# A change to a kernel

A Trainium2 kernel in raw Bass for eight cores. Each change is traced through the code before it is run; then its result is given, and at the end why.

## The inputs

From the reference program:

~~~python
D_MODEL = 1024
BATCH = 8
SEQ = 2048
DEPTH = 1
HEAD_DIM = 64
ATTN_HEADS = 8
DILATION_GROUPS = ((128, 1), (512, 4), (2048, 16))
N_GROUPS = len(DILATION_GROUPS)
ATTN_WIDTH = ATTN_HEADS * HEAD_DIM
QKV_WIDTH = N_GROUPS * ATTN_WIDTH
BLOCK = 128
ROPE_THETA = 10000.0
NEG_INF = -1e30
SSM_GROUP = 16
SSM_GROUPS = 32
SSM_WIDTH = SSM_GROUP * SSM_GROUPS
SSM_STATE = 64
DT_MIN = 1e-3
DT_MAX = 1e-1
N_BRANCH = 2
IN_WIDTH = 3 * QKV_WIDTH + SSM_WIDTH + N_BRANCH * D_MODEL
D_FF = -(-(8 * D_MODEL) // (3 * 256)) * 256
DN_ALPHA = (2.0 * DEPTH) ** 0.25
DN_BETA = (8.0 * DEPTH) ** -0.25
LN_EPS = 1e-5
def setup_inputs(seed: int = 0) -> dict:
    key = jax.random.key(seed)
    ks = jax.random.split(key, 24)
    f32 = jnp.float32
    L = DEPTH
    def nrm(k, shape, scale):
        return jax.random.normal(k, shape, f32) * scale
    x = jax.random.normal(ks[0], (BATCH, SEQ, D_MODEL), f32)
    w_in = nrm(ks[1], (L, D_MODEL, IN_WIDTH), D_MODEL ** -0.5)
    b_gate = nrm(ks[2], (L, N_BRANCH, D_MODEL), 0.02)
    w_attn_br = nrm(ks[3], (L, ATTN_WIDTH, D_MODEL), ATTN_WIDTH ** -0.5)
    w_ssm_br = nrm(ks[4], (L, SSM_WIDTH, D_MODEL), SSM_WIDTH ** -0.5)
    w_out = nrm(ks[5], (L, D_MODEL, D_MODEL), DN_BETA * D_MODEL ** -0.5)
    ssm_a_re = -0.5 + nrm(ks[6], (L, SSM_GROUPS, SSM_STATE), 0.01)
    ssm_a_im = (math.pi * jnp.arange(SSM_STATE, dtype=f32))[None, None, :] + nrm(ks[7], (L, SSM_GROUPS, SSM_STATE), 0.01)
    ssm_log_dt = jax.random.uniform(ks[8], (L, SSM_GROUPS), f32, math.log(DT_MIN), math.log(DT_MAX))
    ssm_b_re = nrm(ks[9], (L, SSM_GROUPS, SSM_STATE, SSM_GROUP), (2 * SSM_GROUP) ** -0.5)
    ssm_b_im = nrm(ks[10], (L, SSM_GROUPS, SSM_STATE, SSM_GROUP), (2 * SSM_GROUP) ** -0.5)
    ssm_c_re = nrm(ks[11], (L, SSM_GROUPS, SSM_GROUP, SSM_STATE), SSM_STATE ** -0.5)
    ssm_c_im = nrm(ks[12], (L, SSM_GROUPS, SSM_GROUP, SSM_STATE), SSM_STATE ** -0.5)
    ssm_d = nrm(ks[13], (L, SSM_WIDTH), 1.0)
    w_glu = nrm(ks[14], (L, SSM_WIDTH, 2 * SSM_WIDTH), SSM_WIDTH ** -0.5)
    ln1_g = 1.0 + nrm(ks[15], (L, D_MODEL), 0.02)
    ln1_b = nrm(ks[16], (L, D_MODEL), 0.02)
    w_ff_gate = nrm(ks[17], (L, D_MODEL, D_FF), D_MODEL ** -0.5)
    w_ff_up = nrm(ks[18], (L, D_MODEL, D_FF), D_MODEL ** -0.5)
    w_ff_down = nrm(ks[19], (L, D_FF, D_MODEL), DN_BETA * D_FF ** -0.5)
    ln2_g = 1.0 + nrm(ks[20], (L, D_MODEL), 0.02)
    ln2_b = nrm(ks[21], (L, D_MODEL), 0.02)
    return {"x": x, "w_in": w_in, "b_gate": b_gate, "w_attn_br": w_attn_br,
            "w_ssm_br": w_ssm_br, "w_out": w_out, "ssm_a_re": ssm_a_re,
            "ssm_a_im": ssm_a_im, "ssm_log_dt": ssm_log_dt, "ssm_b_re": ssm_b_re,
            "ssm_b_im": ssm_b_im, "ssm_c_re": ssm_c_re, "ssm_c_im": ssm_c_im,
            "ssm_d": ssm_d, "w_glu": w_glu, "ln1_g": ln1_g, "ln1_b": ln1_b,
            "w_ff_gate": w_ff_gate, "w_ff_up": w_ff_up, "w_ff_down": w_ff_down,
            "ln2_g": ln2_g, "ln2_b": ln2_b}
~~~

## The kernel

This version passes the check below. Parts that the changes do not touch are left out, as marked.

~~~python
import math
from contextlib import ExitStack
import numpy as np
import concourse.bass as bass
import concourse.mybir as mybir
from concourse.bass_utils import run_bass_kernel_spmd
F32 = mybir.dt.float32
BF16 = mybir.dt.bfloat16
I32 = mybir.dt.int32
AF = mybir.ActivationFunctionType
ALU = mybir.AluOpType
S_LEN = 2048
D = 1024
NKT = 8
# ... lines 15 to 17 left out
DIL = (1, 4, 16)
# ... lines 19 to 22 left out
KROW = 31 * 16
# ... lines 24 to 26 left out
    half = 32
# ... lines 28 to 30 left out
    c["cosT"] = np.tile(np.cos(ang).astype(np.float32), (4, 1))
    c["sinT"] = np.tile(np.sin(ang).astype(np.float32), (4, 1))
# ... lines 33 to 38 left out
def build_program():
    nc = bass.Bass("TRN2", target_bir_lowering=False)
    def din(name, shape, dt=F32):
        return nc.dram_tensor(name, list(shape), dt, kind="ExternalInput").ap()
# ... lines 43 to 45 left out
    w_gate_d = din("w_gate", [8, 128, NKT, 2, 128])
# ... lines 47 to 54 left out
    w_glu_d = din("w_glu", [128, 4, 1024])
    w_ab_d = din("w_attn_br", [128, 4, 1024])
    w_sb_d = din("w_ssm_br", [128, 4, 1024])
    w_out_d = din("w_out", [128, 8, D])
    w_ff_d = din("w_ff", [11, 128, NKT, 2, 256])
    w_fd_d = din("w_ff_down", [128, 22, D])
# ... lines 61 to 64 left out
    gtb = nc.dram_tensor("gtb", [8, 128, NKT, 2, 128], BF16, kind="Internal").ap()
    ffb = nc.dram_tensor("ffb", [11, 128, NKT, 2, 256], BF16, kind="Internal").ap()
    brb = nc.dram_tensor("brb", [128, 20, 1024], BF16, kind="Internal").ap()
    fdb = nc.dram_tensor("fdb", [128, 22, D], BF16, kind="Internal").ap()
    kscr = nc.dram_tensor("kscr", [32, 16, KROW], BF16, kind="Internal").ap()
    def at(name, word, shape, dt):
        return nc.alloc_sbuf_tensor_at(name, list(shape), dt, offset=SBUF0 + 4 * word)
    class Arena:
        def __init__(self, word):
            self.word = word
        def take(self, name, shape, dt):
            n = 1
            for v in shape[1:]:
                n *= v
            t = at(name, self.word, shape, dt)
            self.word += n // 2 if dt == BF16 else n
            assert SBUF0 + 4 * self.word <= 229368, name
            return t
    fixed = Arena(0)
    xT = fixed.take("xT", [128, NKT, S_LEN], BF16)
    ident = fixed.take("ident", [128, 128], BF16)
    ssmc = fixed.take("ssmc", [128, SSMC_W + 6], F32)
    bgate = fixed.take("bgate", [128, 16], F32)
    RHO16 = fixed.take("RHO16", [128, 32], F32)
    TH16 = fixed.take("TH16", [128, 32], F32)
    A0 = fixed.word
    KP = ssmc[:, 0:17]
    CIDX = ssmc[:, 17:145]
    SGN = ssmc[:, 145:146]
    attnT = at("attnT", A0, [128, 4, 4, 512], BF16)
    YgT = at("YgT", A0 + 4096, [128, 4, 4, 512], BF16)
    ar = Arena(A0 + 4096)
# ... lines 97 to 141 stand in the diff
    Wab = at("Wab", A0 + 14336, [128, 4, 1024], BF16)
    Wsb = at("Wsb", A0 + 36352, [128, 4, 1024], BF16)
    Wo = at("Wo", A0 + 40448, [128, 8, 1024], BF16)
    MX = [at("MX%d" % i, A0 + o, [128, 8, 512], BF16) for i, o in enumerate((18432, 22016))]
    WG = [at("WG%d" % i, A0 + o, [128, NKT, 2, 128], BF16)
          for i, o in enumerate((9216, 10240, 11264, 38400, 39424, 20480))]
    NWG = 6
    GT = [[at("GT%d%d" % (i, b), A0 + 35328 + 512 * i + 256 * b, [128, 512], BF16) for b in range(2)] for i in range(2)]
    TM = [[at("TM%d%d" % (i, b), A0 + 33280 + 1024 * i + 512 * b, [128, 512], F32) for b in range(2)] for i in range(2)]
    LN1 = at("LN1", A0 + 24064, [128, 2, D], F32)
    HT1 = [at("HT1%d" % i, A0 + 26112 + 1024 * i, [128, D], F32) for i in range(4)]
# ... lines 153 to 166 left out
    PSALL = es.enter_context(nc.psum_tensor("ps", [128, 8, 512], F32))
    PS = [PSALL[:, i, :] for i in range(8)]
    def sem(name):
        return es.enter_context(nc.semaphore(name))
    def sems(name, n):
        return [sem("%s%d" % (name, i)) for i in range(n)]
    d_ident, d_ssmc, d_rope = sem("d_ident"), sem("d_ssmc"), sem("d_rope")
    d_xin = sems("d_xin", 8)
    d_wqkv = sems("d_wqkv", 2)
    d_wu, d_prm = sem("d_wu"), sem("d_prm")
    d_w1s, d_wds, d_uls, d_ks, d_es = sems("d_w1s", 2), sems("d_wds", 2), sems("d_uls", 4), sem("d_ks"), sems("d_es", 2)
# ... lines 178 to 184 stand in the diff
    g_vones = sem("g_vones")
    p_proj, v_rmul, v_q, g_q = sem("p_proj"), sem("v_rmul"), sem("v_q"), sem("g_q")
    p_v, a_vev = sem("p_v"), sem("a_vev")
    p_qk, a_exp, g_sel, p_pv, v_acc = sem("p_qk"), sem("a_exp"), sem("g_sel"), sem("p_pv"), sem("v_acc")
    a_nln, a_nexp, v_norm = sem("a_nln"), sem("a_nexp"), sem("v_norm")
    v_gen, a_gen = sem("v_gen"), sem("a_gen")
    p_u, a_uev, p_ul, a_ul = sem("p_u"), sem("a_uev"), sem("p_ul"), sem("a_ul")
    g_zero, p_w1, a_w1, p_km, a_km, a_wd = (sem("g_zero"), sem("p_w1"), sem("a_w1"),
                                                    sem("p_km"), sem("a_km"), sem("a_wd"))
    a_ec, g_hp0 = sem("a_ec"), sem("g_hp0")
    p_bu, a_sw, p_y, a_gel, p_yt = sem("p_bu"), sem("a_sw"), sem("p_y"), sem("a_gel"), sem("p_yt")
    p_glu, a_glu, v_ys = sem("p_glu"), sem("a_glu"), sem("v_ys")
    p_gate, a_gate, p_ba, p_bs, v_ma, v_ms, g_mx = (sem("p_gate"), sem("a_gate"), sem("p_ba"), sem("p_bs"),
                                                    sem("v_ma"), sem("v_ms"), sem("g_mx"))
    p_wo, v_res, v_st, a_sq, v_nb, a_ln, v_lg, g_lb = (sem("p_wo"), sem("v_res"), sem("v_st"), sem("a_sq"),
                                                       sem("v_nb"), sem("a_ln"), sem("v_lg"), sem("g_lb"))
    a_hb, p_ht, v_ht = sem("a_hb"), sem("p_ht"), sem("v_ht")
    p_ff, a_sg, v_at, p_dn = sem("p_ff"), sem("a_sg"), sem("v_at"), sem("p_dn")
    x_tiles = x_d.rearrange("(j p) d -> j p d", p=128)
    o_tiles = out_d.rearrange("(j p) d -> j p d", p=128)
    def key_blocks(it, blk):
        nb = S_LEN // (128 * DIL[it % 3])
        return ([blk - 1] if blk % nb else []) + [blk]
    n_masks = {}
    count = 0
    for it in range(6):
# ... lines 211 to 216 stand in the diff
    def chunks(t, n):
        return t.rearrange("p (k c) -> p k c", k=n)
    V = {}
    def dve_program(e):
        dve_prepare(e)
# ... lines 222 to 283 stand in the diff
        return ins.then_inc(v_gen, 1)
    def own(e):
        if k[0]:
            e.wait_ge(v_gen, k[0])
# ... lines 288 to 312 left out
    def dve_prepare(e):
# ... lines 314 to 323 left out
        kb = KP.rearrange("p (o k) -> p o k", o=1).to_broadcast([128, 32, 17])
# ... lines 325 to 391 left out
    def phases(e, q, step):
        ec = ECB[q % 2]
        if step == 0:
            if q >= 2:
                e.wait_ge(d_es[q % 2], 16)
            tt(e, ec[:, 1, :].rearrange("p (g c) -> p g c", g=8),
               CIDX.rearrange("p (o c) -> p o c", o=1).to_broadcast([128, 8, 128]),
               over_cols(TH16[:, 8 * q:8 * q + 8], 128), ALU.mult)
        elif step == 1:
            cp(e, ec[:, 0, :].bitcast(I32), ec[:, 1, :])
        elif step == 2:
            cp(e, ec[:, 0, :], ec[:, 0, :].bitcast(I32))
        else:
            tt(e, ec[:, 1, :], ec[:, 1, :], ec[:, 0, :], ALU.subtract)
            magnitude(e, ec[:, 0, :], ec[:, 1, :])
            V["turn", q] = k[0]
    def states_scan(e, q):
        ec, es2 = EQ[q % 2][:, 0, :], EQ[q % 2][:, 1, :]
# ... lines 410 to 426 left out
    def states_out(e, q):
        ec, es2 = EQ[q % 2][:, 0, :], EQ[q % 2][:, 1, :]
# ... lines 429 to 431 left out
        if q:
            e.wait_ge(p_y, 4 * q)
        tt(e, HP[:, :, 1:128], BM1[:].rearrange("p (g c) -> p g c", g=8)[:, :, 0:127],
           BM2[:].rearrange("p (g c) -> p g c", g=8)[:, :, 0:127], ALU.subtract)
        V["hp", q] = k[0]
    def y_out(e, q):
        for hb in range(2):
            e.wait_ge(p_yt, 2 * q + hb + 1)
            cp(e, YgT[:, :, q, :].rearrange("p a (c t) -> p a c t", t=16)[:, :, :, 8 * hb:8 * hb + 8],
               PS[6 + hb].bitcast(BF16).rearrange("p (t a c) -> p a c t", t=8, a=4))
# ... lines 442 to 448 stand in the diff
            states_out(e, q)
# ... lines 450 to 452 left out
    def ln_stats(e, c):
        for i in range(4):
            j = 4 * c + i
            for nh in range(2):
                hsl = slice(nh * 512, (nh + 1) * 512)
# ... lines 458 to 537 left out
    def dve_ffn(e):
        for qt in range(4):
# ... lines 540 to 555 left out
            for jj in range(4):
                j = qt * 4 + jj
                pre = PRE[j % 2]
                for nh in range(2):
# ... lines 560 to 568 left out
                    e.scalar_tensor_tensor(out=pre[:, hsl], in0=XJ[j % 2][:, hsl], scalar=ALPHA, in1=PS[4 + nh],
                                           op0=ALU.mult, op1=ALU.add).then_inc(v_res, 1)
                e.wait_ge(v_res, 32 + 2 * j + 2)
                dve_norm(e, j, pre, ST[j % 2])
# ... lines 573 to 644 stand in the diff
                               lhsT=block_cols(xT[:, kt, :], d, bp * 2 + sub), rhs=WB[it % 2][:, kt, 512:768],
                               start=(kt == 0), stop=(kt == NKT - 1))
        ins.then_inc(p_v, 1)
    def pe_prepare(e):
        def transpose_x(j):
# ... lines 650 to 653 left out
            for kt in range(NKT):
                ins = e.transpose(pst[:, kt * 128:(kt + 1) * 128], xin[j % 8][:, kt * 128:(kt + 1) * 128], ident[:])
            ins.then_inc(p_xt, 1)
        def maps(q):
            e.wait_ge(v_gen, V["ls", q])
# ... lines 659 to 676 left out
        def chunk_inputs(q):
            e.wait_ge(a_uev, 16)
            for hb in range(2):
# ... lines 680 to 682 left out
                for i in range(8):
                    g8, mh = divmod(8 * hb + i, 2)
                    src = U_sb[:, 8 * q + g8, mh * 8:(mh + 1) * 8, :].rearrange("p s h -> p (s h)")
# ... lines 686 to 697 left out
        for bp in range(8):
# ... lines 699 to 714 left out
    def pe_scan(e):
        def chunk_states(q):
# ... lines 717 to 722 left out
            for g8 in range(8):
# ... lines 724 to 729 left out
                for half in range(2):
                    for mh in range(2):
                        ins = e.matmul(PS[2 + g8 // 4][64 * half:64 * half + 64, csl],
                                       lhsT=w[:, mh * 128 + 64 * (1 - half):mh * 128 + 64 * (1 - half) + 64],
                                       rhs=u[:, mh * 128:(mh + 1) * 128], start=(mh == 0), stop=(mh == 1),
                                       tile_position=(0, 64 * half))
# ... lines 736 to 767 left out
    def pe_mix(e):
        def mixing(tc):
            csl = slice(tc * 512, (tc + 1) * 512)
            if tc == 0:
                e.wait_ge(d_wbr, 16)
                e.wait_ge(v_gen, V["yg", 3])
            for f in range(4):
                n = tc * 4 + f
                for which in range(2):
                    if f >= 2:
                        e.wait_ge(v_ys if which == 0 else a_glu, n - 1)
                    elif tc:
                        e.wait_ge(v_ma if which == 0 else v_ms, tc * 8 - 1 + f)
                    col = (f + 4 * which) * 128
                    for kt in range(4):
                        ins = e.matmul(PS[2 * (f % 2) + which], lhsT=Wglu[:, kt, col:col + 128], rhs=YgT[:, tc, kt, :],
                                       start=(kt == 0), stop=(kt == 3))
# ... lines 785 to 791 stand in the diff
                    if 2 * n + br >= 2:
                        e.wait_ge(a_gate, 2 * n + br - 1)
                    for kt in range(NKT):
                        ins = e.matmul(PS[4 + br], lhsT=WG[n % NWG][:, kt, br, :], rhs=xT[:, kt, csl],
                                       start=(kt == 0), stop=(kt == NKT - 1))
                    ins.then_inc(p_gate, 1)
# ... lines 798 to 845 left out
    def pe_ffn(e):
        e.wait_ge(v_ms, 32)
        for qt in range(4):
            if qt != 2 and qt != 3:
                e.wait_ge(v_ht, 4 * qt + 4)
            for f in range(22):
                n = qt * 22 + f
                kk = n // 2
# ... lines 854 to 880 left out
                    ins.then_inc(p_dn, 1)
# ... lines 882 to 926 stand in the diff
            e.wait_ge(p_xt, j + 1)
            e.activation(out=xT[:, :, j * 128:(j + 1) * 128], in_=chunks(PS[6 + j % 2].bitcast(BF16), NKT),
                         func=AF.Copy).then_inc(a_xev, 1)
        def go(out, in_, func, scale=1.0, bias=0.0):
            e.activation(out=out, in_=in_, func=func, scale=scale, bias=bias).then_inc(a_gen, 1)
        def maps_out(q):
            for hb in range(2):
                e.wait_ge(p_w1, 2 * q + hb + 1)
                if q >= 2 and hb == 0:
                    e.wait_ge(d_w1s[q % 2], 16)
                e.activation(out=W1B[q % 2][:, hb * 1024:(hb + 1) * 1024], in_=PS[2 + hb].bitcast(BF16),
                             func=AF.Copy).then_inc(a_w1, 1)
            e.wait_ge(v_gen, V["xr", q])
            if q >= 2:
                e.wait_ge(d_wds[q % 2], 16)
# ... lines 942 to 968 left out
        for bp in range(8):
# ... lines 970 to 1059 left out
    def pool_program(e):
        e.dma_start(out=ident[:], in_=ident_d).then_inc(d_ident, 16)
        def load_x(j):
            if j >= 8:
                e.wait_ge(p_xt, j - 7)
            e.dma_start(out=xin[j % 8][:], in_=x_tiles[j]).then_inc(d_xin[j % 8], 16)
        def load_qkv(it):
            if it == 1:
                e.wait_ge(p_u, 16)
                e.wait_ge(p_km, 4)
# ... lines 1070 to 1075 stand in the diff
        e.memset(X1[:], 0.0).then_inc(g_zero, 1)
        e.memset(KSB[:], 0.0).then_inc(g_zero, 1)
# ... lines 1078 to 1117 stand in the diff
        e.dma_start(out=XJ[j % 2][:], in_=x_tiles[j]).then_inc(d_xj[j % 2], 16)
    def ln_shift(e, c, i):
        j = 4 * c + i
        e.wait_ge(v_lg, j + 1)
        e.tensor_tensor(out=HT1[i][:], in0=HT1[i][:], in1=LN1[:, 1, :], op=ALU.add).then_inc(g_lb, 1)
# ... lines 1123 to 1130 stand in the diff
                e.wait_ge(v_ms, n + 1)
                if tc >= 2 and dt == 0:
                    e.wait_ge(p_wo, 8 * (tc - 1))
                e.tensor_tensor(out=MX[tc % 2][:, dt, :], in0=TM[n % 2][0][:], in1=TM[n % 2][1][:],
# ... lines 1135 to 1141 stand in the diff
                for j in range(4 * tc - 2, 4 * tc + 2):
                    load_x_rows(e, j)
# ... lines 1144 to 1149 left out
    def pool_ffn(e):
        for j in range(16):
            e.wait_ge(v_lg, 17 + j)
            e.tensor_tensor(out=PRE[j % 2][:], in0=PRE[j % 2][:], in1=LN2[:, 1, :], op=ALU.add).then_inc(g_lb, 1)
            e.wait_ge(g_lb, 17 + j)
            e.dma_start(out=o_tiles[j], in_=PRE[j % 2][:]).then_inc(d_out[j % 2], 16)
    def sp_program(e):
# ... lines 1157 to 1193 left out
        for q in range(4):
            e.wait_ge(a_ec, 2 * q + 2)
            e.dma_start(out=escr[q], in_=ECB[q % 2][:]).then_inc(d_es[q % 2], 16)
        for i in range(2):
            e.wait_ge(d_w1s[i], 32)
            e.wait_ge(d_wds[i], 32)
            e.wait_ge(d_es[i], 32)
        for i in range(4):
            e.wait_ge(d_uls[i], 32)
        e.wait_ge(d_kx, 64 * 16)
        for q in range(4):
# ... lines 1205 to 1231 stand in the diff
                e.wait_ge(p_ff, 4 * (kk - NWS + 1))
            e.dma_start(out=WF[kk % NWS][:], in_=ffb[kk % 11]).then_inc(d_wf[kk % NWS], 16)
        def load_h_rows(j):
            e.wait_ge(v_res, 32 + 2 * (j - 1) if j >= 2 else 32)
# ... lines 1236 to 1247 stand in the diff
                e.wait_ge(p_ba, 16)
                load_wf(0)
# ... lines 1250 to 1256 left out
        e.wait_ge(p_gate, 64)
        load_wf(6)
        e.wait_ge(d_cd, 32)
# ... lines 1260 to 1262 left out
        e.dma_start(out=Wdn[:, 0:14, :], in_=fdb[:, 0:14, :]).then_inc(d_wdn, 16)
# ... lines 1264 to 1332 left out
    for it in range(6):
        hq, g = divmod(it, 3)
        q, k, v = (w_in[:, i * 1536 + g * 512 + hq * 256:i * 1536 + g * 512 + hq * 256 + 256] for i in range(3))
        per_it.append(by_row(np.concatenate([halves(q), halves(k), v], axis=1)))
# ... lines 1337 to 1347 left out
    nb = x.shape[0]
# ... lines 1349 to 1360 left out
~~~

## The check

Each version is built for the chip and then run in the instruction-level simulator with its race detector on. The run must end, and the outputs must be finite and agree with the reference within bounds. A version can fail by a data race, a semaphore race, a deadlock, NaN or inf, wrong values, a read of memory that it has not written, or a refusal by the build. The simulator fills memory that was never written with NaN and refuses most reads of bytes that still belong to an earlier tile. The race detector takes semaphore waits and drains, with what follows from them, as order. Queue order serves between TensorE's matmuls and transposes, except in the row-tile case below; on another engine it does not order a compute instruction's write after an earlier compute instruction's read, whatever the distance. It also counts as data races, when nothing orders them, two engines on one PSUM bank and 32-partition quadrant, reads included; two matmuls from different row tiles of one tiling mode into one bank and quadrant; and two Pool instructions in which different Q7 cores both read or both write the same 16 partitions, the cores being counted from each operand's start partition. A wait on an engine's compute instruction covers its earlier compute instructions. Most reads of SBUF or PSUM bytes last written under another tensor's name are refused, padding included.

## Change 1, to the kernel above

~~~diff
--- before.py
+++ after.py
@@ -97,45 +97,48 @@
     cosT = ar.take("cosT", [128, S_LEN], F32)
     sinT = ar.take("sinT", [128, S_LEN], F32)
     ACC = ar.take("ACC", [128, 4, S_LEN], F32)
-    RT = [[ar.take("rt%d%d" % (i, k), [128, 512], F32) for k in range(4)] for i in range(2)]
+    RA, RB = ar.take("RA", [128, 512], F32), ar.take("RB", [128, 512], F32)
+    RC, RD = ([ar.take("%s%d" % (nm, i), [128, 512], F32) for i in range(2)] for nm in ("RC", "RD"))
     WB = [ar.take("WB%d" % i, [128, NKT, 768], BF16) for i in range(2)]
-    Qg = ar.take("Qg", [128, 2, S_LEN], BF16)
-    Kg = ar.take("Kg", [128, 2, S_LEN], BF16)
-    Vaug = ar.take("Vaug", [128, 16, 4, 128], BF16)
+    Qg, Kg = [], []
+    for i in range(2):
+        Qg.append(ar.take("Qg%d" % i, [128, 2, S_LEN], BF16))
+        Kg.append(ar.take("Kg%d" % i, [128, 2, S_LEN], BF16))
+    Vaug = [ar.take("Vaug%d" % i, [128, 16, 4, 128], BF16) for i in range(2)]
     PB = [ar.take("PB%d" % i, [128, 4, 2, 128], BF16) for i in range(2)]
-    ZT = [at("ZT%d" % i, ar.word + 2048 * i, [128, S_LEN], F32) for i in range(2)]
-    xin = [ar.take("xin%d" % i, [128, D], BF16) for i in range(8)]
-    ECB = [ar.take("ECB%d" % i, [128, 2, 1024], F32) for i in range(2)]
+    ZT = ar.take("ZT", [128, 2, 512], F32)
+    ECB = [at("ECB%d" % i, A0 + 2048 * i, [128, 2, 1024], F32) for i in range(2)]
+    xin = [at("xin%d" % i, A0 + 37888 + 512 * i, [128, D], BF16) for i in range(8)]
     PRM = at("PRM", A0 + 4096, [128, SSMP_W], F32)
     SC = at("SC", A0 + 6400, [128, 16, 32], F32)
     U_sb = at("U_sb", A0 + 8192, [128, 32, 16, 16], BF16)
     W1B = [at("W1B%d" % i, A0 + 12288 + 1024 * i, [128, 2048], BF16) for i in range(2)]
     WDB = [at("WDB%d" % i, A0 + 14336 + 1024 * i, [128, 2048], BF16) for i in range(2)]
     GX = at("GX", A0 + 16384, [128, 2048], F32)
-    GX2 = at("GX2", A0 + 18432, [128, 2048], F32)
+    GX2 = at("GX2", A0 + 29696, [128, 2048], F32)
     PEX, PTU, PKI = (at(nm, A0 + 16384 + 544 * i, [128, 32, 17], F32) for i, nm in enumerate(("PEX", "PTU", "PKI")))
-    PKF = at("PKF", A0 + 18432, [128, 32, 17], F32)
-    Wu = at("Wu", A0 + 23552, [128, NKT, 512], BF16)
-    X1 = at("X1", A0 + 25600, [128, 32, 32], F32)
-    XRF = at("XRF", A0 + 26624, [128, 8, 17, 16], F32)
-    LSB = at("LSB", A0 + 28800, [128, 8, 256], BF16)
+    PKF = at("PKF", A0 + 29696, [128, 32, 17], F32)
+    Wu = at("Wu", A0 + 22528, [128, NKT, 512], BF16)
+    X1 = at("X1", A0 + 24576, [128, 32, 32], F32)
+    XRF = at("XRF", A0 + 25600, [128, 8, 17, 16], F32)
+    LSB = at("LSB", A0 + 27776, [128, 8, 256], BF16)
+    PI = at("PI", A0 + 28800, [128, 32, 17], F32)
     ULB = [at("ULB%d" % i, A0 + 2048 + 512 * i, [128, 1024], BF16) for i in range(4)]
-    ar = Arena(A0 + 39936)
-    KSB = ar.take("KSB", [128, 4, 2, KROW], BF16)
+    KSB = at("KSB", A0 + 31744, [128, 4, 2, KROW], BF16)
+    ar = Arena(A0 + 41984)
     X2 = ar.take("X2", [128, 32, 16], F32)
     Y1 = ar.take("Y1", [128, 32, 16], F32)
     Y2 = ar.take("Y2", [128, 32, 16], F32)
     PR = ar.take("PR", [128, 32, 17], F32)
-    PI = ar.take("PI", [128, 32, 17], F32)
-    MQ = [at("MQ%d" % i, A0 + 16384 + 7168 * i, [128, 5, 2048], BF16) for i in range(2)]
+    MQ = [at("MQ%d" % i, A0 + o, [128, 5, 2048], BF16) for i, o in enumerate((16384, 23552))]
     WI = [MQ[i][:, 3:5, :].rearrange("p a (g m c) -> p (a g) m c", g=4, m=2) for i in range(2)]
-    EQ = [at("EQ%d" % i, A0 + 21504 + 7168 * i, [128, 2, 1024], F32) for i in range(2)]
-    ar = Arena(A0 + 30720)
+    EQ = [at("EQ%d" % i, A0 + o, [128, 2, 1024], F32) for i, o in enumerate((21504, 33792))]
+    Ytok = at("Ytok", A0 + 28672, [128, 16, 128], BF16)
+    ar = Arena(A0 + 29696)
     BM1 = ar.take("BM1", [128, 1024], F32)
     BM2 = ar.take("BM2", [128, 1024], F32)
     BSW = ar.take("BSW", [128, 1024], F32)
     BGS = ar.take("BGS", [128, 1024], F32)
-    Ytok = ar.take("Ytok", [128, 16, 128], BF16)
     HP = at("HP", A0 + 35840, [128, 8, 128], BF16)
     YS = [at("YS%d" % i, A0 + 16384 + 1024 * i, [128, 4, 512], BF16) for i in range(2)]
     Wglu = at("Wglu", A0 + 12288, [128, 4, 1024], BF16)
@@ -178,7 +181,8 @@
     d_kx = sem("d_kx")
     d_mq, d_eq = sems("d_mq", 2), sems("d_eq", 2)
     d_wbr, d_wg, d_wo = sem("d_wbr"), sems("d_wg", NWG), sem("d_wo")
-    d_cg, d_cf, d_cd, d_cb = sem("d_cg"), sem("d_cf"), sem("d_cd"), sem("d_cb")
+    d_wgf, d_gs = sems("d_wgf", NWG), sems("d_gs", NWG)
+    d_cf, d_cd, d_cb = sem("d_cf"), sem("d_cd"), sem("d_cb")
     d_ln1, d_ln2, d_wdn, d_wf = sem("d_ln1"), sem("d_ln2"), sem("d_wdn"), sems("d_wf", NWS)
     d_xj, d_hs, d_out, d_hj = sems("d_xj", 2), sems("d_hs", 4), sems("d_out", 2), sems("d_hj", 2)
     p_xt, a_xev = sem("p_xt"), sem("a_xev")
@@ -211,6 +215,8 @@
         for blk in range(16):
             count += len(key_blocks(it, blk))
             n_masks[it, blk] = count
+    def units(bi):
+        return range(3 * bi // 2, 3 * (bi + 1) // 2)
     def block_cols(t, d, bi):
         r, b = divmod(bi, S_LEN // (128 * d))
         return t[:, b * 128 * d:(b + 1) * 128 * d].rearrange("p (a r) -> p a r", r=d)[:, :, r]
@@ -222,62 +228,85 @@
         e.wait_ge(p_w1, 8)
         e.wait_ge(p_km, 4)
         e.wait_ge(a_wd, 4)
-        for i in range(2):
-            e.wait_ge(d_w1s[i], 32)
-            e.wait_ge(d_wds[i], 32)
         e.wait_ge(d_rope, 32)
+        for u in range(16):
+            rope(e, 0, u)
         for it in range(6):
-            hq, g = divmod(it, 3)
-            d = DIL[g]
-            for c in range(8):
-                n = it * 8 + c
-                qk, tc = divmod(c, 4)
-                b1, b2 = (0, 1) if c % 2 == 0 else (2, 3)
-                ra, rb, rc, rd = RT[c % 2]
-                csl = slice(tc * 512, (tc + 1) * 512)
-                cs, sn = cosT[:, csl], sinT[:, csl]
-                e.wait_ge(p_proj, 2 * n + 1)
-                e.tensor_tensor(out=ra[:], in0=PS[b1], in1=cs, op=ALU.mult).then_inc(v_rmul, 1)
-                if n >= 2:
-                    e.wait_ge(g_q, n - 1)
-                e.tensor_tensor(out=rc[:], in0=PS[b1], in1=sn, op=ALU.mult).then_inc(v_rmul, 1)
-                e.wait_ge(p_proj, 2 * n + 2)
-                e.tensor_tensor(out=rb[:], in0=PS[b2], in1=sn, op=ALU.mult).then_inc(v_rmul, 1)
-                e.tensor_tensor(out=rd[:], in0=PS[b2], in1=cs, op=ALU.mult).then_inc(v_rmul, 1)
-                e.wait_ge(v_rmul, 4 * n + 3)
-                e.tensor_tensor(out=(Qg if qk == 0 else Kg)[:, 0, csl], in0=ra[:], in1=rb[:],
-                                op=ALU.subtract).then_inc(v_q, 1)
-            if it == 3:
-                for i in range(4):
-                    e.wait_ge(d_uls[i], 32)
-                norm_mul(e, 0)
-                e.wait_ge(v_norm, 4)
-            if it == 1:
-                e.wait_ge(d_ks, 16 * 16)
             for bi in range(16):
-                if 1 <= it <= 4 and bi in (3, 5, 7, 9):
-                    phases(e, it - 1, (bi - 3) // 2)
-                nb = S_LEN // (128 * d)
-                r, b = divmod(bi, nb)
-                po = PS[4 + bi % 2]
-                dst = ACC[:, :, b * 128 * d:(b + 1) * 128 * d].rearrange("p h (m r) -> p h m r", r=d)[:, :, :, r]
-                src = po.rearrange("p (h m) -> p h m", h=4)
-                e.wait_ge(p_pv, it * 16 + bi + 1)
-                if g == 0:
-                    e.tensor_copy(out=dst, in_=src).then_inc(v_acc, 1)
-                else:
-                    if bi == 0:
-                        e.wait_ge(v_acc, it * 16)
-                    e.tensor_tensor(out=dst, in0=src, in1=dst, op=ALU.add).then_inc(v_acc, 1)
+                if it < 5:
+                    if it == 0 and bi == 0:
+                        e.wait_ge(d_ks, 16 * 16)
+                    for u in units(bi):
+                        if u < 16:
+                            rope(e, it + 1, u)
+                phases_step(e, it, bi)
+                if it == 3 and bi % 4 == 0:
+                    norm_mul(e, 0, bi // 4)
+                if it == 0 and bi == 0:
+                    for i in range(2):
+                        e.wait_ge(d_w1s[i], 32)
+                        e.wait_ge(d_wds[i], 32)
+                accumulate(e, it, bi)
         dve_scan(e)
         dve_mix(e)
         dve_ffn(e)
-    def norm_mul(e, hq):
-        for hh in range(4):
-            h = hq * 4 + hh
-            e.wait_ge(a_nexp, h + 1)
-            e.tensor_tensor(out=attnT[64 * (h % 2):64 * (h % 2) + 64, :, h // 2, :], in0=chunks(ACC[0:64, hh, :], 4),
-                            in1=chunks(ZT[1][0:64, :], 4), op=ALU.mult).then_inc(v_norm, 1)
+    def rope(e, it, u):
+        c, half = divmod(u, 2)
+        n = it * 8 + c
+        qk, tc = divmod(c, 4)
+        ps = PS[2 * (c % 2) + half if it == 0 else 6 + half]
+        csl = slice(tc * 512, (tc + 1) * 512)
+        cs, sn = cosT[:, csl], sinT[:, csl]
+        e.wait_ge(p_proj, 2 * n + half + 1)
+        if half == 0:
+            if n:
+                e.wait_ge(v_q, n)
+            e.tensor_tensor(out=RA[:], in0=ps, in1=cs, op=ALU.mult).then_inc(v_rmul, 1)
+            if n >= 2:
+                e.wait_ge(g_q, n - 1)
+            e.tensor_tensor(out=RC[n % 2][:], in0=ps, in1=sn, op=ALU.mult).then_inc(v_rmul, 1)
+        else:
+            e.tensor_tensor(out=RB[:], in0=ps, in1=sn, op=ALU.mult).then_inc(v_rmul, 1)
+            e.tensor_tensor(out=RD[n % 2][:], in0=ps, in1=cs, op=ALU.mult).then_inc(v_rmul, 1)
+            e.wait_ge(v_rmul, 4 * n + 3)
+            e.tensor_tensor(out=(Qg if qk == 0 else Kg)[it % 2][:, 0, csl], in0=RA[:], in1=RB[:],
+                            op=ALU.subtract).then_inc(v_q, 1)
+    def accumulate(e, it, bi):
+        d = DIL[it % 3]
+        r, b = divmod(bi, S_LEN // (128 * d))
+        dst = ACC[:, :, b * 128 * d:(b + 1) * 128 * d].rearrange("p h (m r) -> p h m r", r=d)[:, :, :, r]
+        src = PS[4 + bi % 2].rearrange("p (h m) -> p h m", h=4)
+        e.wait_ge(p_pv, it * 16 + bi + 1)
+        if it == 3 and bi % 4 == 0:
+            e.wait_ge(v_norm, bi + 4)
+        if it % 3 == 0:
+            e.tensor_copy(out=dst, in_=src).then_inc(v_acc, 1)
+        else:
+            if bi == 0:
+                e.wait_ge(v_acc, it * 16)
+            e.tensor_tensor(out=dst, in0=src, in1=dst, op=ALU.add).then_inc(v_acc, 1)
+    PHASE_STEPS = {(0, 3): (0, 0), (0, 5): (0, 1), (0, 7): (0, 2), (0, 9): (0, 3),
+                   (1, 3): (1, 0), (1, 5): (1, 1), (1, 7): (1, 2), (1, 9): (1, 3),
+                   (2, 0): (2, 0), (2, 1): (2, 1), (2, 3): (2, 2), (2, 4): (2, 3),
+                   (2, 7): (3, 0), (2, 9): (3, 1), (2, 11): (3, 2), (2, 12): (3, 3)}
+    PHASE_SINES = {(0, 11): 0, (1, 11): 1, (2, 6): 2, (2, 14): 3}
+    def phases_step(e, it, bi):
+        if (it, bi) in PHASE_STEPS:
+            q, step = PHASE_STEPS[it, bi]
+            if (q, step) == (1, 0):
+                for i in range(4):
+                    e.wait_ge(d_uls[i], 32)
+            phases(e, q, step)
+    def norm_mul(e, hq, tc):
+        if hq == 0 and tc == 0:
+            for i in range(2):
+                e.wait_ge(d_es[i], 32)
+        csl = slice(tc * 512, (tc + 1) * 512)
+        for pr in range(2):
+            e.wait_ge(a_nexp, 8 * hq + 2 * tc + pr + 1)
+            for i in range(2):
+                e.tensor_tensor(out=attnT[64 * i:64 * i + 64, tc, 2 * hq + pr, :], in0=ACC[0:64, 2 * pr + i, csl],
+                                in1=ZT[0:64, i, :], op=ALU.mult).then_inc(v_norm, 1)
     k = [0]
     def mark(ins):
         k[0] += 1
@@ -442,7 +471,8 @@
         V["yg", q] = k[0]
     def dve_scan(e):
         states_scan(e, 0)
-        norm_mul(e, 1)
+        for tc in range(4):
+            norm_mul(e, 1, tc)
         states_out(e, 0)
         for q in range(1, 4):
             states_scan(e, q)
@@ -573,72 +603,86 @@
     def pe_program(e):
         e.wait_ge(d_ident, 16)
         pe_prepare(e)
+        e.wait_ge(a_w1, 8)
+        for u in range(16):
+            qk_proj(e, 0, u)
+        scores(e, 0, 0)
         for it in range(6):
-            hq, g = divmod(it, 3)
-            d = DIL[g]
-            wb = WB[it % 2]
-            e.wait_ge(d_wqkv[it % 2], 16 * (it // 2 + 1))
-            for c in range(8):
-                n = it * 8 + c
-                qk, tc = divmod(c, 4)
-                for half in range(2):
-                    bank = 2 * (c % 2) + half
-                    if c >= 2:
-                        e.wait_ge(v_rmul, 4 * (n - 2) + 2 + 2 * half)
-                    elif it:
-                        e.wait_ge(a_exp, 16 * it)
-                    else:
-                        e.wait_ge(a_uev, 16)
-                        e.wait_ge(a_w1, 8)
-                    off = (qk * 2 + half) * 128
-                    for kt in range(NKT):
-                        ins = e.matmul(PS[bank], lhsT=wb[:, kt, off:off + 128],
-                                       rhs=xT[:, kt, tc * 512:(tc + 1) * 512], start=(kt == 0), stop=(kt == NKT - 1))
-                    ins.then_inc(p_proj, 1)
-            if it:
-                for bp in range(8):
-                    values_proj(e, it, bp)
-            def scores(bi):
-                if bi == 0:
-                    e.wait_ge(v_q, 8 * (it + 1))
-                    e.wait_ge(g_q, 8 * (it + 1))
-                    e.wait_ge(a_vev, 8 * (it + 1))
-                else:
-                    e.wait_ge(a_exp, 16 * it + bi)
-                for hh in range(4):
-                    for ki, kb in enumerate(key_blocks(it, bi)):
-                        for half in range(2):
-                            ins = e.matmul(PSALL[:, hh, ki * 128:(ki + 1) * 128],
-                                           lhsT=block_cols(Kg[32 * hh:32 * hh + 32, half, :], d, kb),
-                                           rhs=block_cols(Qg[32 * hh:32 * hh + 32, half, :], d, bi),
-                                           start=(half == 0), stop=(half == 1), tile_position=(32 * hh, 0))
-                ins.then_inc(p_qk, 1)
-            def values(bi):
-                kbs = key_blocks(it, bi)
-                e.wait_ge(g_sel, n_masks[it, bi])
-                if it == 0 and bi == 0:
-                    e.wait_ge(g_vones, 1)
-                    e.wait_ge(v_gen, V["tap", 3])
-                if 16 * it + bi >= 2:
-                    e.wait_ge(v_acc, 16 * it + bi - 1)
-                for hh in range(4):
-                    for ki, kb in enumerate(kbs):
-                        ins = e.matmul(PS[4 + bi % 2][:, hh * 128:(hh + 1) * 128], lhsT=Vaug[:, kb, hh, :],
-                                       rhs=PB[bi % 2][:, hh, ki, :], start=(ki == 0), stop=(ki == len(kbs) - 1))
-                ins.then_inc(p_pv, 1)
-            scores(0)
             for bi in range(16):
-                if bi + 1 < 16:
-                    scores(bi + 1)
-                values(bi)
+                if it < 5:
+                    for u in units(bi):
+                        if u < 16:
+                            qk_proj(e, it + 1, u)
+                        else:
+                            values_proj(e, it + 1, u - 16)
+                if bi < 15:
+                    scores(e, it, bi + 1)
+                elif it < 5:
+                    scores(e, it + 1, 0)
+                values(e, it, bi)
         pe_scan(e)
         pe_mix(e)
         pe_ffn(e)
+    def qk_proj(e, it, u):
+        c, half = divmod(u, 2)
+        n = it * 8 + c
+        qk, tc = divmod(c, 4)
+        if u == 0:
+            e.wait_ge(d_wqkv[it % 2], 16 * (it // 2 + 1))
+        if it == 0:
+            bank = 2 * (c % 2) + half
+            if c >= 2:
+                e.wait_ge(v_rmul, 4 * (n - 2) + 2 + 2 * half)
+        else:
+            bank = 6 + half
+            if c:
+                e.wait_ge(v_rmul, 4 * (n - 1) + 2 + 2 * half)
+            elif it == 1:
+                e.wait_ge(a_ul, 8)
+            else:
+                e.wait_ge(a_vev, 8 * it)
+        off = (qk * 2 + half) * 128
+        for kt in range(NKT):
+            ins = e.matmul(PS[bank], lhsT=WB[it % 2][:, kt, off:off + 128], rhs=xT[:, kt, tc * 512:(tc + 1) * 512],
+                           start=(kt == 0), stop=(kt == NKT - 1))
+        ins.then_inc(p_proj, 1)
+    def scores(e, it, bi):
+        d = DIL[it % 3]
+        if bi == 0:
+            e.wait_ge(v_q, 8 * (it + 1))
+            e.wait_ge(g_q, 8 * (it + 1))
+        if it or bi:
+            e.wait_ge(a_exp, 16 * it + bi)
+        for hh in range(4):
+            for ki, kb in enumerate(key_blocks(it, bi)):
+                for half in range(2):
+                    ins = e.matmul(PSALL[:, hh, ki * 128:(ki + 1) * 128],
+                                   lhsT=block_cols(Kg[it % 2][32 * hh:32 * hh + 32, half, :], d, kb),
+                                   rhs=block_cols(Qg[it % 2][32 * hh:32 * hh + 32, half, :], d, bi),
+                                   start=(half == 0), stop=(half == 1), tile_position=(32 * hh, 0))
+        ins.then_inc(p_qk, 1)
+    def values(e, it, bi):
+        kbs = key_blocks(it, bi)
+        if bi == 0:
+            e.wait_ge(a_vev, 8 * (it + 1))
+        e.wait_ge(g_sel, n_masks[it, bi])
+        if it == 0 and bi == 0:
+            e.wait_ge(g_vones, 2)
+            e.wait_ge(v_gen, V["tap", 3])
+        if 16 * it + bi >= 2:
+            e.wait_ge(v_acc, 16 * it + bi - 1)
+        for hh in range(4):
+            for ki, kb in enumerate(kbs):
+                ins = e.matmul(PS[4 + bi % 2][:, hh * 128:(hh + 1) * 128], lhsT=Vaug[it % 2][:, kb, hh, :],
+                               rhs=PB[bi % 2][:, hh, ki, :], start=(ki == 0), stop=(ki == len(kbs) - 1))
+        ins.then_inc(p_pv, 1)
     def values_proj(e, it, bp):
         d = DIL[it % 3]
         bank = (6 if it else 4) + bp % 2
-        if bp >= 2 or it >= 2:
+        if bp >= 2:
             e.wait_ge(a_vev, it * 8 + bp - 1)
+        elif it:
+            e.wait_ge(v_rmul, 4 * (8 * it + 7) + 2 + 2 * bp)
         for sub in range(2):
             for kt in range(NKT):
                 ins = e.matmul(PS[bank][:, sub * 256:(sub + 1) * 256],
@@ -785,7 +829,10 @@
                     ins.then_inc(p_glu, 1)
             for dt in range(8):
                 n = tc * 8 + dt
-                e.wait_ge(d_wg[n % NWG], 16 * (n // NWG + 1))
+                if n < 8:
+                    e.wait_ge(d_wgf[n % NWG], 16 * (n // NWG + 1))
+                else:
+                    e.wait_ge(d_wg[n % NWG], 16 * (n // NWG - (1 if n % NWG < 2 else 0)))
                 for br in range(2):
                     if tc >= 3 and dt == 0:
                         e.wait_ge(v_ht, 4 * (tc - 2))
@@ -882,45 +929,51 @@
     def act_program(e):
         act_prepare(e)
         for it in range(6):
-            if it:
-                for bp in range(8):
-                    values_out(e, it, bp)
-            if it == 3:
-                norm_exp(e, 0)
             for bi in range(16):
-                n = 16 * it + bi
-                nk = len(key_blocks(it, bi))
-                e.wait_ge(p_qk, n + 1)
-                if n >= 2:
-                    e.wait_ge(p_pv, n - 1)
-                e.activation(out=PB[bi % 2][:, :, 0:nk, :],
-                             in_=PSALL[:, 0:4, 0:nk * 128].rearrange("p h (k q) -> p h k q", k=nk),
-                             func=AF.Exp, scale=0.125).then_inc(a_exp, 1)
-                if 1 <= it <= 4 and bi == 13:
-                    ec = ECB[(it - 1) % 2]
-                    e.wait_ge(v_gen, V["turn", it - 1])
+                exponential(e, it, bi)
+                if it < 5:
+                    for u in units(bi):
+                        if u >= 16:
+                            values_out(e, it + 1, u - 16)
+                if it == 3 and bi in (0, 2, 5, 9):
+                    norm_exp(e, 0, (0, 2, 5, 9).index(bi))
+                if (it, bi) in PHASE_SINES:
+                    q = PHASE_SINES[it, bi]
+                    ec = ECB[q % 2]
+                    e.wait_ge(v_gen, V["turn", q])
                     e.activation(out=ec[:, 1, :], in_=ec[:, 1, :], func=AF.Sin, scale=SGN).then_inc(a_ec, 1)
                     e.activation(out=ec[:, 0, :], in_=ec[:, 0, :], func=AF.Sin, scale=-TWO_PI,
                                  bias=math.pi / 2).then_inc(a_ec, 1)
-        norm_exp(e, 1)
+        for tc in range(4):
+            norm_exp(e, 1, tc)
         act_scan(e)
         act_mix(e)
         act_ffn(e)
-    def norm_exp(e, hq):
+    def exponential(e, it, bi):
+        n = 16 * it + bi
+        nk = len(key_blocks(it, bi))
+        e.wait_ge(p_qk, n + 1)
+        if n >= 2:
+            e.wait_ge(p_pv, n - 1)
+        e.activation(out=PB[bi % 2][:, :, 0:nk, :],
+                     in_=PSALL[:, 0:4, 0:nk * 128].rearrange("p h (k q) -> p h k q", k=nk),
+                     func=AF.Exp, scale=0.125).then_inc(a_exp, 1)
+    def norm_exp(e, hq, tc):
         e.wait_ge(v_acc, 48 * (hq + 1))
-        for hh in range(4):
-            h = 4 * hq + hh
-            if h:
-                e.wait_ge(a_nexp, h)
-            e.activation(out=ZT[0][64:128, :], in_=ACC[64:128, hh, :], func=AF.Ln).then_inc(a_nln, 1)
-            e.wait_ge(a_nln, h + 1)
-            if h:
-                e.wait_ge(v_norm, h)
-            e.activation(out=ZT[1][0:64, :], in_=ZT[0][64:128, :], func=AF.Exp, scale=-1.0).then_inc(a_nexp, 1)
+        for pr in range(2):
+            n = 8 * hq + 2 * tc + pr
+            if n:
+                e.wait_ge(a_nexp, n)
+            e.activation(out=ZT[64:128, :, :], in_=ACC[64:128, 2 * pr:2 * pr + 2, tc * 512:(tc + 1) * 512],
+                         func=AF.Ln).then_inc(a_nln, 1)
+            e.wait_ge(a_nln, n + 1)
+            if n:
+                e.wait_ge(v_norm, 2 * n)
+            e.activation(out=ZT[0:64, :, :], in_=ZT[64:128, :, :], func=AF.Exp, scale=-1.0).then_inc(a_nexp, 1)
     def values_out(e, it, bp):
         bank = (6 if it else 4) + bp % 2
         e.wait_ge(p_v, 8 * it + bp + 1)
-        e.activation(out=Vaug[:, bp * 2:bp * 2 + 2, :, 0:64],
+        e.activation(out=Vaug[it % 2][:, bp * 2:bp * 2 + 2, :, 0:64],
                      in_=PS[bank].rearrange("p (s h c) -> p s h c", s=2, h=4), func=AF.Copy).then_inc(a_vev, 1)
     def act_prepare(e):
         def x_out(j):
@@ -1070,6 +1123,18 @@
             if it >= 2:
                 e.wait_ge(p_v, 8 * (it - 1))
             e.dma_start(out=WB[it % 2][:], in_=w_qkv_d[it]).then_inc(d_wqkv[it % 2], 16)
+        def copies(it):
+            if it == 0:
+                e.wait_ge(d_ks, 16 * 16)
+                for lo, src in ((0, w_glu_d), (4, w_ab_d), (8, w_sb_d)):
+                    e.dma_start(out=brb[:, lo:lo + 4, :], in_=src).then_inc(d_cb, 16)
+            if it == 1:
+                e.dma_start(out=brb[:, 12:20, :], in_=w_out_d).then_inc(d_cb, 16)
+            for kk in {1: (0, 1), 2: (2, 3, 4, 5), 3: (6, 7, 8, 9), 4: (10,)}.get(it, ()):
+                e.dma_start(out=ffb[kk], in_=w_ff_d[kk]).then_inc(d_cf, 16)
+            if it >= 4:
+                fsl = slice(11 * (it - 4), 11 * (it - 3))
+                e.dma_start(out=fdb[:, fsl, :], in_=w_fd_d[:, fsl, :]).then_inc(d_cd, 16)
         for j in range(4):
             load_x(j)
         load_qkv(0)
@@ -1078,40 +1143,38 @@
         for j in range(4, 16):
             load_x(j)
         e.dma_start(out=Wu[:], in_=w_u_d).then_inc(d_wu, 16)
-        e.memset(Vaug[:, :, :, 64:128], 1.0).then_inc(g_vones, 1)
+        e.memset(Vaug[0][:, :, :, 64:128], 1.0).then_inc(g_vones, 1)
+        e.wait_ge(p_xt, 16)
+        e.memset(Vaug[1][:, :, :, 64:128], 1.0).then_inc(g_vones, 1)
+        load_qkv(1)
+        for c in range(8):
+            rope_add(e, 0, c)
         for it in range(6):
-            if it + 1 < 6:
-                load_qkv(it + 1)
-            if it == 0:
-                e.wait_ge(d_rope, 32)
-                e.dma_start(out=brb[:, 0:4, :], in_=w_glu_d).then_inc(d_cb, 16)
-                e.dma_start(out=brb[:, 4:8, :], in_=w_ab_d).then_inc(d_cb, 16)
-                e.dma_start(out=brb[:, 8:12, :], in_=w_sb_d).then_inc(d_cb, 16)
-                e.dma_start(out=brb[:, 12:20, :], in_=w_out_d).then_inc(d_cb, 16)
-                e.dma_start(out=gtb[0:4], in_=w_gate_d[0:4]).then_inc(d_cg, 16)
-                e.dma_start(out=gtb[4:8], in_=w_gate_d[4:8]).then_inc(d_cg, 16)
-            elif it <= 3:
-                for kk in range(4 * it - 4, min(11, 4 * it)):
-                    e.dma_start(out=ffb[kk], in_=w_ff_d[kk]).then_inc(d_cf, 16)
-            else:
-                fsl = slice(11 * (it - 4), 11 * (it - 3))
-                e.dma_start(out=fdb[:, fsl, :], in_=w_fd_d[:, fsl, :]).then_inc(d_cd, 16)
-            for c in range(8):
-                n = it * 8 + c
-                qk, tc = divmod(c, 4)
-                e.wait_ge(v_rmul, 4 * n + 4)
-                e.tensor_tensor(out=(Qg if qk == 0 else Kg)[:, 1, tc * 512:(tc + 1) * 512], in0=RT[c % 2][2][:],
-                                in1=RT[c % 2][3][:], op=ALU.add).then_inc(g_q, 1)
             for bi in range(16):
-                e.wait_ge(a_exp, 16 * it + bi + 1)
-                kbs = key_blocks(it, bi)
-                for ki, kb in enumerate(kbs):
-                    pv = PB[bi % 2][:, :, ki, :]
-                    sg = 1 if kb == bi else -1
-                    e.affine_select(out=pv, in_=pv, pattern=[[0, 4], [sg, 128]], base=0, channel_multiplier=-sg,
-                                    compare_op=ALU.is_ge, fill=0.0).then_inc(g_sel, 1)
+                mask(e, it, bi)
+                if it < 5:
+                    for u in units(bi):
+                        if u < 16 and u % 2:
+                            rope_add(e, it + 1, u // 2)
+                if bi == 0:
+                    if it < 4:
+                        load_qkv(it + 2)
+                    copies(it)
         pool_mix(e)
         pool_ffn(e)
+    def rope_add(e, it, c):
+        n = it * 8 + c
+        qk, tc = divmod(c, 4)
+        e.wait_ge(v_rmul, 4 * n + 4)
+        e.tensor_tensor(out=(Qg if qk == 0 else Kg)[it % 2][:, 1, tc * 512:(tc + 1) * 512], in0=RC[n % 2][:],
+                        in1=RD[n % 2][:], op=ALU.add).then_inc(g_q, 1)
+    def mask(e, it, bi):
+        e.wait_ge(a_exp, 16 * it + bi + 1)
+        for ki, kb in enumerate(key_blocks(it, bi)):
+            pv = PB[bi % 2][:, :, ki, :]
+            sg = 1 if kb == bi else -1
+            e.affine_select(out=pv, in_=pv, pattern=[[0, 4], [sg, 128]], base=0, channel_multiplier=-sg,
+                            compare_op=ALU.is_ge, fill=0.0).then_inc(g_sel, 1)
     def load_x_rows(e, j):
         if j >= 2:
             e.wait_ge(v_res, 2 * (j - 1))
@@ -1123,8 +1186,17 @@
         e.wait_ge(g_lb, j + 1)
         e.dma_start(out=hscr[j * 128:(j + 1) * 128, :], in_=HT1[i][:]).then_inc(d_hs[i], 16)
     def pool_mix(e):
-        e.wait_ge(v_norm, 8)
+        e.wait_ge(v_norm, 32)
         e.memset(HP[:, :, 0:1], 0.0).then_inc(g_hp0, 1)
+        def load_wg(n):
+            if n == 5:
+                e.wait_ge(p_y, 12)
+            if n >= NWG:
+                e.wait_ge(p_gate, 2 * (n - NWG) + 2)
+                e.wait_ge(d_gs[n % NWG], 16)
+            e.dma_start(out=WG[n % NWG][:], in_=w_gate_d[n]).then_inc(d_wgf[n % NWG], 16)
+        for n in range(6):
+            load_wg(n)
         for tc in range(4):
             for dt in range(8):
                 n = tc * 8 + dt
@@ -1135,7 +1207,9 @@
                                 op=ALU.add).then_inc(g_mx, 1)
                 if tc >= 2 and 3 <= dt < 7:
                     ln_shift(e, tc - 2, dt - 3)
-                if n == 0:
+                if n < 2:
+                    load_wg(6 + n)
+                if n == 2:
                     load_x_rows(e, 0)
                     load_x_rows(e, 1)
             if tc:
@@ -1205,27 +1279,29 @@
             if q == 0:
                 e.wait_ge(v_q, 48)
                 e.wait_ge(g_q, 48)
-                e.wait_ge(p_v, 40)
+                e.wait_ge(p_v, 48)
             elif q == 1:
-                e.wait_ge(p_qk, 96)
-                e.wait_ge(p_v, 48)
+                e.wait_ge(p_pv, 80)
             else:
                 e.wait_ge(p_y, 4 * (q - 1))
             e.dma_start(out=MQ[q % 2][:], in_=mscr[q]).then_inc(d_mq[q % 2], 16)
             e.dma_start(out=EQ[q % 2][:], in_=escr[q]).then_inc(d_eq[q % 2], 16)
             if q == 2:
-                e.wait_ge(v_norm, 8)
+                e.wait_ge(v_norm, 32)
                 e.wait_ge(d_cb, 64)
                 e.dma_start(out=Wglu[:], in_=brb[:, 0:4, :]).then_inc(d_wbr, 16)
         e.dma_start(out=Wab[:], in_=brb[:, 4:8, :]).then_inc(d_wbr, 16)
         e.dma_start(out=Wsb[:], in_=brb[:, 8:12, :]).then_inc(d_wbr, 16)
-        e.wait_ge(d_cg, 32)
         lnt_v = lnt_d.rearrange("p (k d) -> p k d", k=4)
+        def store_wg(n):
+            e.wait_ge(d_wgf[n % NWG], 16 * (n // NWG + 1))
+            e.dma_start(out=gtb[n], in_=WG[n % NWG][:]).then_inc(d_gs[n % NWG], 16)
         def load_wg(n):
-            if n == 5:
-                e.wait_ge(p_y, 12)
-            if n >= NWG:
-                e.wait_ge(p_gate, 2 * (n - NWG) + 2)
+            e.wait_ge(p_gate, 2 * (n - NWG) + 2)
+            if n < 16:
+                e.wait_ge(d_gs[(n - 8) % NWG], 16 * ((n - 8) // NWG + 1))
+                if n < 14:
+                    e.wait_ge(d_gs[n % NWG], 16 * ((n - NWG) // NWG + 1))
             e.dma_start(out=WG[n % NWG][:], in_=gtb[n % 8]).then_inc(d_wg[n % NWG], 16)
         def load_wf(kk):
             if kk >= NWS:
@@ -1236,12 +1312,14 @@
             e.wait_ge(d_hs[j % 4], 16 * (j // 4 + 1))
             e.dma_start(out=XJ[j % 2][:], in_=hscr[j * 128:(j + 1) * 128, :]).then_inc(d_hj[j % 2], 16)
         for n in range(6):
-            load_wg(n)
+            store_wg(n)
             if n == 2:
                 e.dma_start(out=Wo[:], in_=brb[:, 12:20, :]).then_inc(d_wo, 16)
         e.wait_ge(p_y, 16)
         e.dma_start(out=LN1[:], in_=lnt_v[:, 0:2, :]).then_inc(d_ln1, 16)
-        for n in range(6, 32):
+        store_wg(6)
+        store_wg(7)
+        for n in range(8, 32):
             load_wg(n)
             if n == 24:
                 e.wait_ge(d_cf, 176)
~~~

### Trace

1. The hunks in order.
 - Layout: RT becomes RA, RB, RC×2, RD×2; Qg, Kg, Vaug doubled; ZT shrunk; ECB, xin, GX2, PKF, Wu, X1, XRF, LSB, PI, KSB, EQ1, Ytok, BM moved.
 - Semaphores: d_cg out; d_wgf and d_gs in.
 - `units`: 24 projection units over 16 blocks.
 - DVE: rope, accumulate, phases_step and norm_mul interleaved; d_w1s/d_wds, d_ks and d_uls waits relocated, d_es waits added in norm_mul.
 - PE: qk_proj (banks 6, 7 for it≥1), scores, values, values_proj waits, gate waits.
 - ACT: exponential, norm_exp per tc, sines, values_out.
 - Pool: copies, memset of Vaug1, rope_add, mask, gate loads.
 - SP: MQ/EQ waits, gate stores and reloads.

2. Layout in words from A0: RA 16384, RB 16896, RC 17408, RD 18432, end 19456; WB 19456–25600; Qg0 25600, Kg0 27648, Qg1 29696, Kg1 31744; Vaug0 33792, Vaug1 37888–41984; PB to 43008; ZT to 44032. X2/Y1/Y2/PR end at 44064, below Wo's unchanged end 44544, so space holds.

3. Preparation overlaps. GX2 and PKF lie under Qg1, KSB (31744–33728) under Kg1, xin exactly under Vaug1, X2/Y1 under PB, PI (28800–29344) under Kg0. Is KSB drained before Kg1 is written? DVE has `e.wait_ge(d_ks, 16 * 16)` before rope(1,0), and Pool's half follows v_rmul. Is xin consumed? `e.wait_ge(p_xt, 16)` precedes the Vaug1 memset. ACT's first PB write follows p_qk 1, hence v_q 8, hence dve_prepare. WB1 over Wu and X1 keeps load_qkv(1)'s p_u and p_km waits. These close.

4. Removed d_w1s/d_wds waits. W1B/WDB are 12288–16384, inside ACC and outside the rope scratch. The waits now stand before accumulate(0,0), the first ACC write. Closed.

5. Rope scratch. RA at n waits `v_q` n, so the earlier subtract has read RA and RB; RB follows on the same path. RC/RD[n%2] wait g_q n-1, the add of n-2. RD is written after the same wait. Closed.

6. PSUM banks 6 and 7. qk_proj(1,0) waits a_ul 8, and the earlier scores(0,0) waits v_q 8, behind DVE preparation. For c≥1, half 0 waits 4(n-1)+2, exactly both multiplies of bank 6; half 1 waits 4(n-1)+4. values_proj bp 0 and 1 wait 4(8it+7)+2 and +4. Later bp waits a_vev for bp-2; the next group waits a_vev 8·it. The Trainium skill's PSUM page makes a same-bank overlap of two engines an error; every handover here has a count.

7. Deadlock over the interleave? units(0)=0; units(1)=1,2; units(10)=15; units(11)=16,17; units(15)=22,23. PE at bi 3 runs u=4,5, needing ropes 2 and 3, which DVE makes at bi 1 and 2, after accumulates PE already fed. PE bi 11 needs ropes 14 and 15, made at DVE bi 9 and 10. PE bi 13 runs bp 3 and 4; bp 4 needs bp 2 out, at ACT bi 12, whose scores were issued at PE bi 11. PE bi 15's bp 7 needs bp 5, at ACT bi 14. scores(it+1,0) needs ropes finished at bi 10. Pool's adds follow masks one block behind at most. No cycle.

8. Double buffers. Qg/Kg[(it+1)%2] are rewritten in loop it; DVE has passed accumulate(it-1,15), so p_pv 16·it covers the earlier scores on PE. Vaug[(it+1)%2] is written by ACT after exponential's p_pv wait. load_qkv(it+2) waits p_v 8(it+1), for it≥1 the last reader of that WB; for it 0 the last reader is qk_proj(0,15), covered by Pool's earlier v_rmul 32 wait in rope_add(0,7). The ones half of both Vaugs is covered by g_vones 2.

9. Phases. ECB1 lies over ULB: phases(1,0) waits four d_uls at 32. q=2,3 wait d_es 16. attnT later overwrites ECB: norm_mul(0,0) waits both d_es at 32. Sines for q=2 at ACT (2,6) and q=3 at (2,14) follow DVE steps at (2,4) and (2,12). SP needs a_ec 8, reached in it 2, before the it 3 wait.

10. Normalization. ACT n waits a_nexp n before Ln and v_norm 2n before Exp; DVE makes four v_norm per tc. At it 3, accumulate with bi=0,4,8,12 waits v_norm 4,8,12,16, after that tc's ACC columns are read. ACT runs tc at bi 0,2,5,9, ahead of DVE's 0,4,8,12. Could ACT at bi 9 stall on v_norm 12? That comes from DVE bi 8, whose predecessors need only earlier blocks. attnT's index 2hq+pr with i matches h//2, h%2. Both inputs start at partition 0.

11. Scan loads. MQ0 (16384–21504) and EQ0 (21504–23552) cover scratch and WB: v_q 48, g_q 48, p_v 48 close that. MQ1 (23552–28672) covers WB1, Qg0, part of Kg0; EQ1 covers Vaug0: p_pv 80 ends it 4, their last reader. BM over Qg1/Kg1 is written after DVE's p_pv 96. HP's memset waits v_norm 32. TM and GT over EQ1 come after PE's wait on V["yg",3], past all EQ1 reads.

12. Gate weights. Pool loads 0–5 after v_norm 32 (ACC and Vaug1 dead), n=5 after p_y 12. Load 6 waits p_gate 2 and d_gs[0] 16; store 6 waits d_wgf[0] 32, so increments of one semaphore are serial. SP load 8: p_gate 6, d_gs[0] 16 (gtb[0] written), d_gs[2] 16 (slot read). n=12 waits d_gs[0] 32. n=14, 15 wait stores 6, 7. PE counts: n=8 → 16; n=12 → 16; n=14 → 32; n=30 → 64, the fourth reload of slot 0. All agree. Store 5 needs p_y 12, which needs nothing later from SP. Casting loads stay on Pool, as the skill's DMA page requires; stores are BF16 to BF16.

13. Counts elsewhere: d_cb 4×16=64; d_cf 2+4+4+1=11, 176; d_cd 2×16. Wo covers ZT and PB; it is issued after d_wgf[2], behind v_norm 32. Delaying load_x_rows to n=2 only moves its DMAs later in Pool's mixing work; DVE's residual stage follows.

14. Left-out lines in preparation (exact readers of PI, X2, the magnitude helper) cannot be checked; printed waits order DVE preparation before the reuse. The riskiest new access is the MQ1/EQ1 load during group 5, closed by `e.wait_ge(p_pv, 80)`; next is the gate slot recycling, closed by the d_gs counts. The forecast is a pass, with residual doubt on the hidden lines.

Verdict before the run: it passes the check (chance of passing: 80 in 100).

### Result

The version deadlocked.

~~~text
DeadlockException: Deadlock detected!
simulate(): machine quiescent with 5 timeline(s) still parked — deadlock:
  Core 0: ACT waits for DVE, DVE waits for PE, PE waits for ACT.
  Core 0: ACT is stuck at I-11280 (EventSemaphore, just before kernel.py:972): v_norm (Sem190) is 4 and must be >= 6. DVE I-843 (TensorTensor, kernel.py:308) would add 1, but comes 8 instructions after I-835, where DVE is stuck; 27 more instructions would add to it.
  Core 0: DVE is stuck at I-835 (EventSemaphore, just before kernel.py:283): p_pv (Sem186) is 51 and must be >= 52. PE I-5163 (Matmult, kernel.py:676) would add 1, but comes 26 instructions after I-5137, where PE is stuck; 44 more instructions would add to it.
  Core 0: PE is stuck at I-5137 (EventSemaphore, just before kernel.py:659): a_exp (Sem184) is 51 and must be >= 52. ACT I-11284 (Activation, kernel.py:958) would add 1, but comes 4 instructions after I-11280, where ACT is stuck; 44 more instructions would add to it.
  Core 0: PL is stuck at I-12466 (EventSemaphore, just before kernel.py:1176): a_exp (Sem184) is 51 and must be >= 52. ACT I-11284 (Activation, kernel.py:958) would add 1, but comes 4 instructions after I-11280, where ACT is stuck; 44 more instructions would add to it.
  Core 0: SP is stuck at I-12996 (EventSemaphore, just before kernel.py:1287): v_q (Sem179) is 35 and must be >= 48. DVE I-855 (TensorTensor, kernel.py:272) would add 1, but comes 20 instructions after I-835, where DVE is stuck; 12 more instructions would add to it.
~~~

## Trying a fix

ACT, in `norm_exp(e, 0, 1)` after block 2 of `it` 3, is at n = 3 and wants `v_norm` 6. The mark stands at 4, and the next two come from `norm_mul(e, 0, 1)`, which DVE runs at block 4. DVE is still at `accumulate(e, 3, 3)`, wanting `p_pv` 52. PE must first issue `scores(e, 3, 4)`, which wants `a_exp` 52, the exponential of block 3, queued on ACT behind the stuck wait. The change's `bi in (0, 2, 5, 9)` set this off: each odd n needs two products of the same quarter, so quarter tc must follow exponential 4·tc-1. Blocks 5 and 9 repeat the slip for quarters 2 and 3. Running ACT's quarters at DVE's blocks 0, 4, 8, 12 mends all three and leaves DVE's ACC order alone.

~~~diff
--- before.py
+++ after.py
@@ -936,6 +936,6 @@
                         if u >= 16:
                             values_out(e, it + 1, u - 16)
-                if it == 3 and bi in (0, 2, 5, 9):
-                    norm_exp(e, 0, (0, 2, 5, 9).index(bi))
+                if it == 3 and bi % 4 == 0:
+                    norm_exp(e, 0, bi // 4)
                 if (it, bi) in PHASE_SINES:
                     q = PHASE_SINES[it, bi]
~~~

At ACT block 4·tc the exponential of that block is already issued, so PE can finish values 4·tc-1 and project unit 6·tc where it is a rope unit, and DVE reaches its products. The exponential itself needs nothing behind that DVE point. At block 12, `values_out(e, 4, 2)` needs only the evacuation at block 11. Counts and space stay unchanged. The remaining risk is a fault in the scan or mixing that the deadlock hid, some of it on left-out lines. Chance of passing: 83 in 100.

The patched version passed the check.

The run confirms that the two changed lines remove the deadlock and that nothing behind it fails the check; the patched version was not run on a chip. The patch cures the fault and gives up ACT's lead of two or three blocks over DVE in quarters 1 to 3. The forecast's "needs only the evacuation at block 11" is false: `values_out(e, 4, 2)` waits `p_v` 35, whose projection on PE follows `values(3,11)` and thus `v_acc` 58.

## Why change 1 failed

The rule comes from the code's in-order waits: a wait inside a block loop may ask only for counts whose suppliers do not need anything that the waiting engine runs after that wait; here that was its next block. The old kernel ran all of hq 0's `norm_exp` and `norm_mul` before loop 3's block loop, so no later block stood inside the exchange.

A chip would hang too: the Trainium skill's page on debugging hangs names an unsatisfiable set of semaphore waits as a cause.

The trace in hindsight. Step 10 went wrong: it asked "Could ACT at bi 9 stall on v_norm 12?" and answered that DVE block 8 supplies it. That tested only the first pair of the call, n = 6. The second pair, n = 7, needs v_norm 14, which DVE makes at block 12. It also took ACT "ahead of DVE's 0,4,8,12" as harmless, though being ahead is what makes the second pair wait for a later block.

Working through the first uneven call, ACT block 2, with both pairs would have shown the cycle. The calls at blocks 5 and 9 have the same shape (v_norm 10 and 14), but no run reached them in their old places.

Step 7's "No cycle" covered the projections, the ropes and their adds, and the next loop's first scores. It left the norm exchange out of its graph, so step 14's forecast of a pass rested on an incomplete check.

To carry over. When a two-engine handshake is spread over the blocks of a software pipeline, compute the count that every inner pass of each call waits for, not only the first, and find the block at which the partner supplies it. Then follow that partner's earlier waits back to see whether they need anything that stands behind the wait on the waiting engine, such as its next block.
